# A change to a kernel

A Trainium2 kernel in raw Bass. Each change is traced through the code before it is run; then its result is given, and at the end why.

## The inputs

From the reference program:

~~~python
D_MODEL = 1024
BATCH = 1
SEQ = 256
DEPTH = 4
N_MIXERS = 3
HEAD_DIM = 64
RMS_EPS = 1e-6
SWA_Q_HEADS = D_MODEL // HEAD_DIM
SWA_KV_HEADS = SWA_Q_HEADS // 4
SWA_WINDOW = 128
ROPE_THETA = 150000.0
GLA_HEADS = 4
GLA_DK = D_MODEL // 2
GLA_DV = D_MODEL
GLA_RANK = 16
GLA_TAU = 16.0
GLA_CHUNK = 64
FOX_HEADS = D_MODEL // HEAD_DIM
FOX_BLOCK = 128
D_FF = -(-8 * D_MODEL // (3 * 256)) * 256
DEPTH_2 = 1
MIX_WIDTH = D_MODEL
WIDTH_A = MIX_WIDTH // 2
WIDTH_B = MIX_WIDTH - WIDTH_A
N_HEADS_A = WIDTH_A // HEAD_DIM
DIFF_V_DIM = 2 * HEAD_DIM
N_HEADS_B = WIDTH_B // DIFF_V_DIM
DILATED_PATTERNS = ((128, 1), (512, 4), (2048, 16))
D_FF_2 = 2816
CONV_WIDTH = 3
NUM_BUCKETS = 32
MAX_DISTANCE = 2048
N_BIAS_HEADS = N_HEADS_A + N_HEADS_B
Q_BLOCK = 128
EPS = 1e-6
NEG = -1e30
PROJ_WIDTH = 3 * WIDTH_A + 2 * N_HEADS_B * 2 * HEAD_DIM + WIDTH_B
_drawn_inputs = setup_inputs
def setup_inputs(seed=0):
    out = dict(first_inputs(seed))
    for name, value in second_inputs(seed + 1).items():
        if name != "x":
            out[name + "_2"] = value
    return out
def setup_inputs(seed=0):
    import zlib
    import numpy as np
    out = dict(_drawn_inputs(seed))
    spreads = {}
    factors = {'swa_sinks': 8.0,
     'gla_b_gate': 5.493,
     'gla_head_norm': 4.97,
     'q_norm_a_2': 8.0,
     'k_norm_a_2': 8.0,
     'q_norm_b_2': 6.807,
     'k_norm_b_2': 6.977,
     'lambda_q1_2': 3.159,
     'lambda_k1_2': 2.955,
     'lambda_q2_2': 16.102,
     'lambda_k2_2': 13.156,
     'conv_b_2': 5.098}
    for name, (base, spread) in spreads.items():
        noise = np.random.default_rng([zlib.crc32(name.encode()), seed]).standard_normal(out[name].shape)
        drawn = base * np.exp(spread * noise) if base else spread * noise
        out[name] = __import__('jax').numpy.asarray(drawn.astype(out[name].dtype))
    for name, factor in factors.items():
        out[name] = (out[name] * factor).astype(out[name].dtype)
    return out
~~~

## The kernel

This version passes the check below. Parts that the changes do not touch are left out, as marked.

~~~python
from contextlib import ExitStack
import itertools
import math
import numpy as np
import concourse.bass as bass
from concourse import mybir
F32 = mybir.dt.float32
F32R = mybir.dt.float32r
BF16 = mybir.dt.bfloat16
ACT = mybir.ActivationFunctionType
ALU = mybir.AluOpType
AXX = mybir.AxisListType.X
P = 128
D = 1024
S = 256
C = D // P
FF = 2816
STEPS = FF // 256
UC = 256
UNIT = 2048
RAW = 6
CV = 3
ADA_UNITS = 12
EPS = 1e-6
# ... lines 25 to 30 left out
LAMBDA_INIT = 0.8 - 0.6 * math.exp(0.0)
# ... lines 32 to 45 left out
CST_AT, CST_N = columns([("ones", P), ("ident", P), ("cos", S), ("sin", S), ("perm", P),
# ... lines 47 to 50 left out
CST_NOW = CST_AT["masks"] + 3 * P
# ... lines 52 to 68 left out
        self.final_norm = None
# ... lines 70 to 89 left out
def program(nc, weights, ada, c_in, x_in, cst_in, par_in, w16_in, onehot_in, rows, scratch, out, kinds=KINDS):
    plan = Plan(kinds)
# ... lines 92 to 94 left out
    with ctx:
        def sb(name, shape, dt=F32):
            return ctx.enter_context(nc.sbuf_tensor(name, shape, dt))
        def sem(name):
            return ctx.enter_context(nc.semaphore(name))
        raw = sb("raw", [P, RAW, UNIT])
        whi = sb("whi", [P, CV, UNIT], F32R)
        wlo = sb("wlo", [P, CV, UNIT], F32R)
        adar = sb("adar", [P, 2, UNIT])
        acc = sb("acc", [P, 2, 512])
        X = sb("X", [P, C, S])
        XN = sb("XN", [P, C, S])
        hhi = sb("hhi", [P, C, S], F32R)
        hlo = sb("hlo", [P, C, S], F32R)
        QT = sb("QT", [P, 8, S])
        KT = sb("KT", [P, 8, S])
        SCR = sb("SCR", [P, 6, 512])
        ahi = sb("ahi", [P, 2, 512], F32R)
        alo = sb("alo", [P, 2, 512], F32R)
        CST = sb("CST", [P, CST_N])
# ... lines 115 to 117 left out
        RB = sb("RB", [P, 2, S])
        MOD = sb("MOD", [P, 48 * len(kinds)])
        AFF = sb("AFF", [P, 2, C])
# ... lines 121 to 128 left out
        epsb, epsd, sublns, eps2 = (eps_both[:, i:i + 1] for i in range(4))
        FW = eps_both[:, 4:4 + C]
        nsink = sb("nsink", [P, 32])
        lam = sb("lam", [P, 8])
        EL = RB[:, 0, 0:16]
        zeros = sb("zeros", [16, P], BF16)
# ... lines 135 to 140 stand in the diff
        DIFF = acc[:, 0, :]
        XR, XR_LOG = acc[:, 1, 0:S], acc[:, 1, S:2 * S]
        IB = [0, 1, 4, 5]
        flat_scr = SCR[:].rearrange("p a b -> p (a b)")
        LC = flat_scr[0:16, 0:3 * S].rearrange("p (a b) -> p a b", a=3)
        LCK = alo[:, 1, S:2 * S]
        ALOW = adar[0:16, 1, 1024:1024 + S]
        def cst(name, n, a=0):
            return CST[:, CST_AT[name] + a:CST_AT[name] + a + n]
# ... lines 150 to 155 left out
        def bc(ap, n):
            return ap.unsqueeze(1).to_broadcast([P, n, ap.shape[1]])
        par_in_s, cst_in_s, x_in_s = sem("par_loaded"), sem("cst_loaded"), sem("x_loaded")
        w16_in_s, oh_in_s = sem("w16_loaded"), sem("onehot_loaded")
        cst2_in_s = sem("cst_first_layer_loaded")
# ... lines 161 to 163 left out
        ada_in = [sem(f"ada_loaded{i}") for i in range(2)]
        ada_early = [sem(f"ada_early_loaded{i}") for i in range(4)]
        ada_first = [sem(f"ada_first_layer_loaded{i}") for i in range(2)]
        hi_done, lo_done, pe_unit = sem("hi_split"), sem("lo_split"), sem("unit_multiplied")
        a_turned = sem("act_product_turned")
        y_part, y_copied, y_done = sem("down_rows_summed"), sem("down_rows_copied"), sem("down_bank_done")
        lo_first = sem("second_unit_low_half_first_chunks")
# ... lines 171 to 177 stand in the diff
        t_x, t_sq, t_sum, t_r = (sem("first_tokens_updated"), sem("first_tokens_squares"),
                                 sem("first_tokens_sums"), sem("first_tokens_roots"))
        t_h, t_hi, t_lo = sem("first_tokens_scaled"), sem("first_tokens_hi"), sem("first_tokens_lo")
        x_ready, aff_s = sem("x_updated"), sem("norm_affine")
        bank_read = sem("projection_read")
        aux_in, aux_pe, aux_roots, aux_done = sem("aux_squares"), sem("aux_product"), sem("aux_roots"), sem("aux_done")
# ... lines 184 to 195 left out
        vec_link, act_link = sem("vec_link"), sem("act_link")
        pro_act, pro_vec, pro_pe = sem("prologue_act"), sem("prologue_vec"), sem("prologue_pe")
        rel_ready = sem("bias_table_ready")
        rel_act, rel_vec, rel_pe = sem("bias_rows_copied"), sem("bias_table_low"), sem("bias_rows_ready")
        bias_out, bias_spread = sem("bias_stored"), sem("bias_repeated")
        bias_in = [sem(f"bias_loaded{i}") for i in range(2)]
        bias_add = sem("bias_counted")
# ... lines 203 to 208 stand in the diff
        def adds_to(n):
            return sum({"ffn": 3, "out": 5, "scaled": 3}.get(plan.place[m], 0) for m in range(n))
        def row_banks(s_):
            return PS[:, 2 * (s_ % 2):2 * (s_ % 2) + 2, :]
        def turned_bank(s_):
            return bank[2 * (s_ % 2)]
        def down_rows(t, h):
            return bank[4 + 2 * h + t]
        def down_copy(t, h):
            return SCR[:, (0, 1, 4, 5)[2 * h + t], :]
# ... lines 219 to 291 left out
        GV = (["z", "ls"] + [f"scan{h}" for h in range(4)] + ["dq", "dqc", "qe", "dk", "kd", "qf"]
# ... lines 293 to 295 left out
        GA = (["alow", "abs", "eneg", "ln1p", "el", "eb", "eq", "ek", "ef1", "ef0", "ef3", "ef2", "sq0", "sq1", "ln0", "rt0", "ln1", "rt1"]
              + ["sq2", "sq3", "silu0", "ln2", "rt2", "ln3", "rt3", "silu1"])
        GP = (["alow", "gate", "kt0", "kt1", "at1", "at0", "at3"] + [f"up{c}{h}" for h in range(4) for c in (0, 1)] + ["at2"]
# ... lines 299 to 317 left out
        def step(engine, name, ins):
            names, done = {"act": (GA, g_act), "vec": (GV, g_vec), "pe": (GP, g_pe)}[engine]
            assert names[step_of[engine]] == name
            step_of[engine] += 1
            ins.then_inc(done, 1)
        def gla_act(act, hi, read, root_set):
# ... lines 324 to 326 left out
            def silu(b):
                act.preload_act_table(ACT.Silu)
                act.wait_ge(bank_read, reads[kinds.index("gla"), 9 + 2 * b])
# ... lines 330 to 343 left out
            def out_hi(h):
                for e in range(2):
                    act.wait_ge(g_vec, gv[f"og{h}{e}"])
                    act.activation(mixed("gla", 2 * h + e)[0], G_GATED[h % 2][:, S * e:S * e + S], ACT.Copy).then_inc(o_hi, 1)
# ... lines 348 to 351 left out
            act.wait_ge(ada_mod, LOOP_ADA[kinds.index("gla")])
# ... lines 353 to 356 left out
            act.activation(onehot, acc[0:32, 1, :], ACT.Copy).then_inc(rel_ready, 1)
            act.activation(relhi[:], par("rel", 12)[0:32], ACT.Copy).then_inc(rel_ready, 1)
# ... lines 359 to 361 left out
            act.activation(acc[0:12, 0, :], bank[4][0:12, :], ACT.Copy).then_inc(rel_act, 1)
# ... lines 363 to 515 left out
        def gla_pe(pe, narrow, unit, idle_products):
# ... lines 517 to 584 left out
            pe.wait_ge(bank_read, reads[kinds.index("gla"), 7])
# ... lines 586 to 600 left out
        def _(sp):
            def load_unit(u, add=0, more=0):
                s_ = u % RAW
                loop = not isinstance(add, int)
                src = weights[bass.ds(sp.snap(u + more) if loop else u, 1)].rearrange("a p n -> p (a n)")
                if u >= RAW:
                    v = u - RAW
                    if v in WHOLE:
                        need = v + 1 + 6 * add
                        sp.wait_ge(pe_unit, sp.snap(need) if loop else need)
                    else:
                        need = splits(v) + 6 * add
                        sp.wait_ge(lo_done, sp.snap(need) if loop else need)
                if loop:
                    sp.nop()
                sp.dma_start(raw[:, s_, :], src).then_inc(raw_in[s_], 16)
            def load_ada(a, chunks=(0, 1)):
                loop = not isinstance(a, int)
                for h in chunks:
                    src = ada[bass.ds(sp.snap(2 * a + h) if loop else 2 * a + h, 1)].rearrange("a p n -> p (a n)")
                    if loop or a:
                        need = 4 * (a - 1) + 2 * (h + 1)
                        sp.wait_ge(ada_dot, sp.snap(need) if loop else need)
                    if loop:
                        sp.nop()
# ... lines 626 to 650 stand in the diff
                    if l and i in (3, 8, 11) and (i == 3 or len(mixer_ada(l)) == 3):
                        load_ada(mixer_ada(l)[(3, 8, 11).index(i)])
                f = plan.uffn[l]
                for u in range(plan.uout[l], f):
                    load_unit(u)
                load_unit(f)
                if l == 0:
                    sp.dma_start(CST[:, CST_NOW:], cst_in[:, CST_NOW:]).then_inc(rest_in_s, 16)
                    sp.dma_start(PAR[:, PAR_NOW:], par_in[:, PAR_NOW:]).then_inc(rest_in_s, 16)
                load_unit(f + 1)
                if more_b2(l):
                    sp.wait_ge(ada_dot, 4 * ADA_UNITS * (l + 1))
                    sp.dma_start(CB[:], bass.AP(tensor=c_in.tensor, offset=D, ap=[[0, P], [1, D]])).then_inc(c_in_s, 16)
                more = l + 1 < L
                a0 = LOOP_ADA[l]
                if kind == "gla":
                    sp.wait_ge(g_vec, len(GV))
                with sp.Fori(0, 5) as i:
                    for st in range(2):
                        for j in range(3):
                            load_unit(f + 2 + 3 * st + j, add=i, more=6 * i)
                        if more:
                            load_ada(a0 + 2 * i + st)
                load_unit(f + FFN_UNITS - 1)
                if more:
                    load_unit(plan.uin[l + 1])
                    load_unit(plan.uin[l + 1] + 1)
                    load_ada(a0 + 10, (0,))
                    load_unit(plan.uin[l + 1] + 2)
                    load_ada(a0 + 10, (1,))
            load_unit(U - 1)
            blocks = ((0, 2), (2, 4), (4, 6), (6, 7), (7, 8))
            for a, b in blocks:
                sp.wait_ge(x_ready, 8 * (plan.norms - 1) + b)
                sp.dma_start(out[:, a:b, :], X[:, a:b, :]).then_inc(out_s, 16)
            sp.wait_ge(out_s, 16 * len(blocks))
        @block.gpsimd
        def _(pool):
            for l, kind in enumerate(kinds):
# ... lines 690 to 699 left out
                if kind == "b2":
                    def bias_load(p):
                        if p == 0:
                            pool.wait_ge(bias_spread, 16)
                            pool.wait_ge(ada_dot, 4 * ADA_UNITS * L)
# ... lines 705 to 709 left out
                        for qt in range(2):
                            src = bass.AP(tensor=scratch.tensor, offset=h0 * P * 512 + P - 1 + P * (1 - qt),
                                          ap=[[511, P], [P * 512, nh], [1, S]])
                            dst = adar[:, p % 2, :].rearrange("p (h t s) -> p h t s", h=4, t=2)[:, 0:nh, qt, :]
                            pool.dma_start(dst, src).then_inc(bias_in[p % 2], 16)
# ... lines 715 to 719 left out
                def normalise(p):
# ... lines 721 to 723 left out
                    if kind == "b2":
                        t = t.rearrange("p h (q s) -> p (h q) s", q=2)
                        pool.tensor_tensor(t, t, rd.unsqueeze(2).to_broadcast([P, 4, S]), ALU.mult).then_inc(p_norm, 1)
                    else:
                        (a, b), (c, d) = segments(kind)
                        pool.tensor_tensor(t[:, :, a:b], t[:, :, a:b], rd[:, 0:2].unsqueeze(2).to_broadcast([P, 2, b - a]), ALU.mult)
                        pool.tensor_tensor(t[:, :, c:d], t[:, :, c:d], rd[:, 2:4].unsqueeze(2).to_broadcast([P, 2, d - c]), ALU.mult).then_inc(p_norm, 1)
                def first_ada(a, h):
                    pool.wait_ge(ada_dot, 4 * (a - 1) + 2 * (h + 1))
                    pool.dma_start(adar[:, h, :], ada[bass.ds(2 * a + h, 1)].rearrange("a p n -> p (a n)")).then_inc(ada_first[h], 16)
# ... lines 734 to 744 left out
                if kind == "b2":
# ... lines 746 to 748 left out
                    for k in range(C):
                        pool.tensor_tensor(X[:, k, :], X[:, k, :], XR, ALU.mult).then_inc(x_rooted, 1)
                    for k in range(C):
                        pool.wait_ge(x_rooted, k + 1)
                        pool.tensor_scalar(X[:, k, :], X[:, k, :], par("gain", 1, 8 * plan.final_norm + k), None, ALU.mult).then_inc(x_ready, 1)
# ... lines 754 to 762 left out
        def _(act):
            n_link = [0]
            def link(ins):
                n_link[0] += 1
                ins.then_inc(act_link, 1)
                act.wait_ge(act_link, n_link[0])
            def hi(u, add=0):
                act.wait_ge(raw_in[u % RAW], 16 * (u // RAW + 1) + 16 * add)
                if u >= CV:
                    if isinstance(add, int):
                        if slot_user(u) >= 0:
                            act.wait_ge(pe_unit, slot_user(u) + 1)
                    else:
                        act.wait_ge(pe_unit, u - CV + 1 + 6 * add)
                act.activation(whi[:, u % CV, :], raw[:, u % RAW, :], ACT.Copy).then_inc(hi_done, 1)
# ... lines 778 to 782 left out
            def squares(n, group):
                k, w = SQUARES[group]
                if n == 0:
                    act.wait_ge(x_in_s, 16)
# ... lines 787 to 793 left out
                act.activation(XN[:, k:k + w, :], X[:, k:k + w, :], ACT.Square).then_inc(norm_sq, 1)
            def norm_roots(n):
# ... lines 796 to 798 left out
                root(RB[:, 0, :], RB[:, 1, :], bank[3][:, 0:S], D, eps2 if n == plan.final_norm else epsb).then_inc(norm_r, 1)
            def final_squares(n):
                act.wait_ge(norm_lo, C * (plan.split_norm(n) + 1))
                for k in range(0, C, 2):
                    act.activation(XN[:, k:k + 2, :], X[:, k:k + 2, :], ACT.Square).then_inc(norm_sq, 1 if k < C - 2 else 2)
# ... lines 804 to 806 left out
            def norm_by_tokens(n, l):
                def high(k, h):
                    act.wait_ge(norm_h if h else t_h, C * plan.split_norm(n) + k + 1 if h else C * l + k + 1)
                    act.activation(hhi[:, k, tokens(h)], XN[:, k, tokens(h)], ACT.Identity, bias=MOD[:, 48 * l + 24 + k:48 * l + 25 + k]).then_inc(norm_hi if h else t_hi, 1)
                def roots(h):
                    act.wait_ge(norm_sum if h else t_sum, n + 1 if h else l + 1)
                    root(RB[:, 0, tokens(h)], RB[:, 1, tokens(h)], sum_bank(h), D).then_inc(norm_r if h else t_r, 1)
                squares(n, 3)
                act.wait_ge(t_x, l + 1)
                act.activation(XN[:, C - 1, tokens(0)], X[:, C - 1, tokens(0)], ACT.Square).then_inc(t_sq, 1)
                act.wait_ge(x_ready, 8 * n)
                act.activation(XN[:, C - 1, tokens(1)], X[:, C - 1, tokens(1)], ACT.Square).then_inc(norm_sq, 1)
# ... lines 819 to 824 left out
                    high(k, 1)
            def norm(n, l=None, which=0):
                if which and by_tokens(l):
                    norm_by_tokens(n, l)
                    return
# ... lines 830 to 842 stand in the diff
            for h in range(2):
                act.wait_ge(c_wide, h + 1)
                e = act.activation(CB[:, 512 * h:512 * h + 512], bank[h], ACT.Silu)
            e.then_inc(c_act, 1)
            softmax_set()
            if has_b2:
                act.wait_ge(final_w, 1)
                link(act.activation(FW, FW, ACT.Ln, bias=epsb[:]))
                act.activation(FW, FW, ACT.Exp, scale=0.5)
                act.wait_ge(pro_pe, 1)
                act.activation(lam[:, 2:4], bank[7][:, 0:2], ACT.Exp).then_inc(pro_act, 1)
            act.wait_ge(pro_vec, 2)
            norm_roots(0)
            for l, kind in enumerate(kinds):
# ... lines 857 to 860 left out
                if kind == "b2":
                    norm_roots(plan.final_norm)
                norm(plan.norm[l], l, 0)
                u0 = plan.uin[l]
                f0 = plan.uffn[l]
# ... lines 866 to 871 stand in the diff
                    unit_read(i, (QT[:, 2 * t:2 * t + 2, :], KT[:, 2 * t:2 * t + 2, :], V[:, :, UC * t:UC * t + UC])[i % 3])
                def rope_read(i):
                    a = aux0[l] + aux.index(i)
                    if a >= 2:
                        act.wait_ge(aux_done, a - 1)
                    unit_read(i, two(SCR[:, aux.index(i) % 2, :]))
                def square_read(i):
# ... lines 879 to 881 left out
                    act.wait_ge(pe_unit, u0 + i + 1)
                    act.activation(SCR[:, k % 2, :], bank[unit_bank(kind, i)][:], ACT.Square).then_inc(aux_in, 1)
                def head_root(i):
# ... lines 885 to 888 left out
                    t = SCR[:, 2 + k % 2, :]
# ... lines 890 to 907 left out
                def probs_copy(p):
# ... lines 909 to 913 left out
                    act.activation(probs_t(kind)[:, 0:h, 0:n], PS[:, 2:2 + h, 0:n], ACT.Copy).then_inc(pt_read, 1)
                def mixed_ready(p):
                    if mixed(kind, p)[0].tensor is hhi[:].tensor:
                        act.wait_ge(pe_unit, u0 + IN_UNITS[kind])
                def mixed_hi(p):
                    act.wait_ge(pv_done, pos0[l] + p + 1)
                    if whole_out(l):
                        act.activation(QT[:, p, :], value_bank(p), ACT.Copy).then_inc(o_whole, 1)
                        return
                    mixed_ready(p)
                    act.activation(mixed(kind, p)[0], value_bank(p), ACT.Copy).then_inc(o_hi, 1)
# ... lines 925 to 927 left out
                def diff_root(p):
                    act.wait_ge(d_sum, p + 1)
                    root(RB[:, 0, :], RB[:, 1, :], diff_bank(p), P, epsd).then_inc(d_root, 1)
                def diff_hi(p):
                    act.wait_ge(d_o, p + 1)
                    act.activation(mixed(kind, p)[0], DIFF[:, S:2 * S], ACT.Copy).then_inc(o_hi, 1)
# ... lines 934 to 942 left out
                if kind == "swa":
                    hi(u0 + 2)
                    if l == 0:
                        act.wait_ge(w16_in_s, 16)
                        act.wait_ge(cst2_in_s, 16)
                        act.activation(w16hi[:].rearrange("p a b -> p (a b)"), SCR[:, 4, 0:2 * P], ACT.Copy).then_inc(pro_act, 1)
# ... lines 949 to 991 left out
                if kind == "fox":
                    hi(u0 + 2)
                    act.activation(LCK, LCK.bitcast(F32), ACT.Copy, scale=0.0).then_inc(lc_hi, 1)
                    act.activation(SEL[:], cst("heads", 16), ACT.Copy).then_inc(lc_hi, 1)
# ... lines 996 to 1001 left out
                    act.activation(LC[:, 1, :], LC[:, 1, :], ACT.Ln, bias=1.0).then_inc(lc_act, 1)
# ... lines 1003 to 1005 left out
                    act.activation(LCK[0:16, :], LC[:, 2, :], ACT.Copy).then_inc(lc_hi, 1)
# ... lines 1007 to 1135 left out
                def ffn_gate(s_, add=0):
                    first = isinstance(add, int)
                    if kind == "b2":
                        for h in range(2):
                            act.wait_ge(pe_unit, (f if s_ == 0 else f + 2 + 3 * (s_ - 1)) + h + 1 + 6 * add)
                            if not (first and s_ == 0):
                                act.wait_ge(a32_done, STEPS * l + s_ + 2 * add)
                            for t in range(2):
                                w = PAR_AT["conv"] + 16 * s_ + 8 * h + 4 * t
                                dst = SCR[:, h, 256 * t:256 * t + 256]
# ... lines 1146 to 1150 left out
                        act.activation(SCR[:, 2, :], src, ACT.Silu).then_inc(sg_done, 1)
                    else:
                        act.wait_ge(pe_unit, (f if s_ == 0 else f + 2 + 3 * (s_ - 1)) + 2 + 6 * add)
                        if not (first and s_ == 0):
                            act.wait_ge(a32_done, STEPS * l + s_ + 2 * add)
                        act.activation(two(SCR[:, 2, :]), row_banks(s_)[:, :, 0:S], ACT.Silu).then_inc(sg_done, 1)
                def ffn_hi(s_, add=0):
# ... lines 1158 to 1163 left out
                    act.activation(ahi[:, s_ % 2, :], src, ACT.Copy).then_inc(ahi_done, 1)
                def down_copies(h):
                    for t in range(2):
                        if (h, t) == (1, 1):
                            act.wait_ge(pe_unit, f + FFN_UNITS - 1)
                        else:
                            act.wait_ge(y_part, 3 * l + 2 * h + t + 1)
                        act.activation(down_copy(t, h), down_rows(t, h)[:], ACT.Copy).then_inc(y_copied, 1)
# ... lines 1172 to 1200 left out
        def _(v):
            n_link = [0]
            def link(ins):
                n_link[0] += 1
                ins.then_inc(vec_link, 1)
                v.wait_ge(vec_link, n_link[0])
            def lo(u, add=0):
                v.wait_ge(hi_done, splits(u) + 6 * add)
                v.tensor_tensor(wlo[:, u % CV, :], raw[:, u % RAW, :], whi[:, u % CV, :].bitcast(F32), ALU.subtract).then_inc(lo_done, 1)
            def lo_part(u, part):
                v.wait_ge(hi_done, splits(u))
                half = slice(UNIT // 2 * part, UNIT // 2 * part + UNIT // 2)
                e = v.tensor_tensor(wlo[:, u % CV, half], raw[:, u % RAW, half], whi[:, u % CV, half].bitcast(F32), ALU.subtract)
                e.then_inc(lo_done if part else lo_first, 1)
            def ada_sum(a, h, par_):
                if isinstance(a, int) and 4 <= a < LOOP_ADA[0]:
                    v.wait_ge(ada_first[h], 16 * (a - 4) + 16)
                elif isinstance(a, int) and a in (1, 2):
                    v.wait_ge(ada_early[2 * (a - 1) + h], 16)
                elif isinstance(a, int) and a < 4:
                    v.wait_ge(ada_in[h], 16 + 16 * (a == 3))
                else:
                    v.wait_ge(ada_in[h], 16 * (a - 7))
                if h == 0 and not (isinstance(a, int) and a < 2):
                    v.wait_ge(ada_mod, a - 1)
                for j in range(2):
                    w = adar[:, h, D * j:D * j + D]
                    if isinstance(a, int) and a in (1, 2):
                        w = raw[:, 2 * a + h, D * j:D * j + D]
                    v.tensor_tensor_reduce(out=w, in0=w, in1=CB[:], scale=1.0, scalar=0.0, op0=ALU.mult, op1=ALU.add,
                                           accum_out=AS[:, par_, 2 * h + j:2 * h + j + 1]).then_inc(ada_dot, 1)
            def ada_add(a, par_, col):
                v.wait_ge(ada_dot, 4 * a + 4)
                v.tensor_tensor(MOD[:, bass.ds(col, 4)], AS[:, par_, :], PAR[:, bass.ds(PAR_AT["ada_b"] + col, 4)], ALU.add).then_inc(ada_mod, 1)
            def ada_all(a):
# ... lines 1236 to 1244 stand in the diff
                v.wait_ge(aff_s, 2 * l + which + 1)
                if kinds[l] == "b2" and which == 0:
                    link(v.tensor_tensor(AFF[:, 0, :], AFF[:, 0, :], par("gain", 8, 8 * plan.final_norm), ALU.mult))
            def final_adds(n):
                for k, after in ((4, 5 * n + 5), (2, None), (1, None)):
                    if after:
# ... lines 1251 to 1254 left out
                    v.tensor_tensor(XN[:, 0:k, :], XN[:, 0:k, :], XN[:, k:2 * k, :], ALU.add).then_inc(norm_add, 1)
            added = [0]
            def add_squares(n, a, b, group=None):
                if group:
                    v.wait_ge(norm_sq, 5 * n + group)
                else:
# ... lines 1261 to 1276 stand in the diff
                                           in1=hhi[:, k, :].bitcast(F32), op0=ALU.add, op1=ALU.subtract).then_inc(norm_lo, 1)
# ... lines 1278 to 1285 stand in the diff
                def scaled(k, h):
                    v.scalar_tensor_tensor(out=XN[:, k, tokens(h)], in0=X[:, k, tokens(h)], scalar=AFF[:, 1, k:k + 1], in1=RB[:, 1, tokens(h)],
                                           op0=ALU.mult, op1=ALU.mult).then_inc(norm_h if h else t_h, 1)
                def low(k, h):
                    v.wait_ge(norm_hi if h else t_hi, C * plan.split_norm(n) + k + 1 if h else C * l + k + 1)
                    v.scalar_tensor_tensor(out=hlo[:, k, tokens(h)], in0=XN[:, k, tokens(h)], scalar=MOD[:, 48 * l + 24 + k:48 * l + 25 + k],
                                           in1=hhi[:, k, tokens(h)].bitcast(F32), op0=ALU.add, op1=ALU.subtract).then_inc(norm_lo if h else t_lo, 1)
                for h in range(2):
                    if h:
                        v.wait_ge(norm_r, n + (plan.final_norm is None or n < plan.final_norm))
                    else:
                        v.wait_ge(t_r, l + 1)
                    for k in range(C):
                        scaled(k, h)
                        if k >= 2:
                            low(k - 2, h)
                    low(C - 2, h)
                    low(C - 1, h)
            v.memset(one_row, 1.0).then_inc(pro_vec, 1)
            link(v.memset(zeros[:], 0.0))
            v.memset(eps2[:], EPS * EPS)
            v.memset(epsb[:], EPS).then_inc(pro_vec, 1)
            v.wait_ge(par_in_s, 16)
            if has_b2:
                v.tensor_tensor(FW, par("gain", C, 8 * plan.final_norm), par("gain", C, 8 * plan.final_norm), ALU.mult).then_inc(final_w, 1)
            link(v.tensor_scalar(nsink[:], par("sinks", 32), -1.0, None, ALU.mult))
            link(v.tensor_scalar(sublns[:], par("subln", 1), 1.0 - LAMBDA_INIT, None, ALU.mult))
# ... lines 1313 to 1323 stand in the diff
                affine(l, 0)
# ... lines 1325 to 1340 stand in the diff
                    k = aux.index(i)
                    a = aux0[l] + k
                    rt = two(SCR[:, k % 2, :])
                    turned = two(SCR[:, 2, :])
                    v.wait_ge(aux_pe, a + 1)
                    v.tensor_tensor(rt, rt, bc(cst("cos", S), 2), ALU.mult)
                    link(v.tensor_tensor(turned, two(aux_bank(kind, k)[:]), bc(cst("sin", S), 2), ALU.mult))
                    dst = QT[:, 2 * k - 2:2 * k, :] if k else KT[:, 0:2, :]
                    v.tensor_tensor(dst, rt, turned, ALU.add).then_inc(aux_done, 1)
                    v.wait_ge(aux_done, a + 1)
                def head_norm(i):
                    k, t = aux.index(i), i // 3
                    v.wait_ge(aux_roots, k + 1)
                    v.wait_ge(bank_read, reads[l, i])
                    x = (QT, KT)[i % 3][:, 2 * t:2 * t + 2, :].rearrange("p a b -> p (a b)")
                    v.scalar_tensor_tensor(out=x, in0=x, scalar=par("qkn", 1, i % 3 + 2 * (t < 2)), in1=SCR[:, 2 + k % 2, :],
                                           op0=ALU.mult, op1=ALU.mult).then_inc(aux_done, 1)
                def mask_max(p):
# ... lines 1359 to 1363 left out
                    elif p >= 2:
# ... lines 1365 to 1395 left out
                def recips(p):
# ... lines 1397 to 1400 left out
                    if not is_diff(kind, p):
                        v.reciprocal(rd, den).then_inc(att_den, 1)
# ... lines 1403 to 1414 left out
                def mixed_lo(p):
                    v.wait_ge(o_hi, halves0(l) + p + 1)
                    h, w = mixed(kind, p)
                    v.tensor_tensor(w, value_bank(p), h.bitcast(F32), ALU.subtract).then_inc(o_lo, 1)
# ... lines 1419 to 1424 left out
                def diff_lo(p):
# ... lines 1426 to 1428 left out
                    v.tensor_tensor(w, DIFF[:, S:2 * S], h.bitcast(F32), ALU.subtract).then_inc(o_lo, 1)
                if l == 0:
                    v.wait_ge(cst2_in_s, 16)
                    v.wait_ge(pro_act, 1 + has_b2)
                    v.tensor_tensor(w16lo[:].rearrange("p a b -> p (a b)"), SCR[:, 4, 0:2 * P], w16hi[:].rearrange("p a b -> p (a b)").bitcast(F32), ALU.subtract).then_inc(pro_vec, 1)
# ... lines 1434 to 1649 left out
                v.wait_ge(pe_unit, plan.uout[l] + OUT_UNITS)
                if by_tokens(l):
                    for h in range(2):
                        k = C - 1
                        v.scalar_tensor_tensor(out=X[:, k, tokens(h)], in0=out_bank(OUT_UNITS - 1, 1)[:, tokens(h)], scalar=MOD[:, 48 * l + 16 + k:48 * l + 17 + k],
                                               in1=X[:, k, tokens(h)], op0=ALU.mult, op1=ALU.add).then_inc(x_ready if h else t_x, 1)
# ... lines 1656 to 1669 left out
                def ffn_act(s_, add=0):
                    if kind == "b2":
                        for h in range(2):
# ... lines 1673 to 1676 left out
                            for tap in range(2):
                                for t in range(2):
                                    w = PAR_AT["conv"] + 16 * s_ + 8 * h + 4 * t + (0 if tap == 0 else 2) + 32 * add
                                    src = b[:, t, 0:S - 1] if tap == 0 else b[:, t, 1:S]
                                    dst = d[:, t, 1:S] if tap == 0 else d[:, t, 0:S - 1]
                                    if tap:
                                        v.wait_ge(cv_vec, base + 1 + t)
                                    v.scalar_tensor_tensor(out=dst, in0=src, scalar=PAR[:, bass.ds(w, 1)], in1=dst, op0=ALU.mult, op1=ALU.add).then_inc(cv_vec, 1)
# ... lines 1685 to 1691 left out
                    if kind == "b2":
                        v.tensor_tensor(SCR[:, 3, :], val, SCR[:, 2, :], ALU.mult).then_inc(a32_done, 1)
                    else:
                        v.tensor_tensor(two(SCR[:, 3, :]), val, two(SCR[:, 2, :]), ALU.mult).then_inc(a32_done, 1)
                def act_lo(s_, add=0):
                    v.wait_ge(ahi_done, STEPS * l + s_ + 1 + 2 * add)
                    src = SCR[:, 3, :] if kind == "b2" else turned_bank(s_)[:]
                    v.tensor_tensor(alo[:, s_ % 2, :], src, ahi[:, s_ % 2, :].bitcast(F32), ALU.subtract).then_inc(alo_done, 1)
# ... lines 1700 to 1732 left out
                for k in range(8):
# ... lines 1734 to 1737 left out
                    else:
                        v.wait_ge(pe_unit, f + FFN_UNITS)
                    v.scalar_tensor_tensor(out=X[:, k, :], in0=down_bank(k), scalar=MOD[:, 48 * l + 40 + k:48 * l + 41 + k],
                                           in1=X[:, k, :], op0=ALU.mult, op1=ALU.add).then_inc(x_ready, 1)
# ... lines 1742 to 1749 left out
        def _(pe):
# ... lines 1751 to 1759 left out
            def project(u, b, token_major=False, middle=None):
# ... lines 1761 to 1772 left out
                m.then_inc(pe_unit, 1)
            def idle_products(n, b):
                full = CST[:].bitcast(BF16)
                for _ in range(n):
                    pe.matmul(bank[b][:], full[:, 0:P], full[:, 0:512], start=True, stop=True)
            def warm(idle, cleared=()):
                full = CST[:].bitcast(BF16)
                none = full[:, 2 * (CST_AT["masks"] + 3 * P):2 * (CST_AT["masks"] + 3 * P) + P]
                for b in cleared:
                    pe.matmul(bank[b][:], none, none[:, 0:1].to_broadcast([P, 512]), start=True, stop=True)
                idle_products(idle, 0)
            def project_pair(u, before, idle=0, source=lambda c: (hhi[:, c, :], hlo[:, c, :]), high=None, cleared=(), first_low=None):
                warm(idle, cleared)
                for b in range(2):
                    pe.matmul(bank[b][:], zeros[:], zeros[:, 0:1].to_broadcast([16, 512]), start=True, stop=True)
# ... lines 1788 to 1792 left out
                if high:
                    high()
                    for b in range(2):
                        for t in range(2):
                            for a in range(2):
                                pe.matmul(bank[b][:, S * t:S * t + S], ws[a][:, (u + b) % CV, P * t:P * t + P], source(0)[0], start=False, stop=False, skip_group_check=True)
                    before(0)
                    for b in range(2):
                        for t in range(2):
                            pe.matmul(bank[b][:, S * t:S * t + S], whi[:, (u + b) % CV, P * t:P * t + P], source(0)[1], start=False, stop=False, skip_group_check=True)
                for c in range(1 if high else 0, C):
                    before(c)
                    if first_low and c == C // 2:
                        unit_ready(u + 1)
                    for b in range(2):
                        for t in range(2):
                            m = split_product(bank[b][:, S * t:S * t + S], lambda a: ws[a][:, (u + b) % CV, UC * c + P * t:UC * c + P * t + P],
                                              lambda x: source(c)[x], False, c == C - 1)
# ... lines 1811 to 1830 stand in the diff
                    if c in (6, 7):
                        pe.wait_ge(norm_sq, 5 * n + c - 2)
                    elif plan.place[n] == "ffn":
                        pe.wait_ge(norm_add, adds_to(n) + c // 2 + 1)
                    elif plan.place[n] == "out":
                        pe.wait_ge(norm_add, adds_to(n) + 5)
                    elif c % 2 == 0:
                        pe.wait_ge(norm_sq, 5 * n + c // 2 + 1)
                    m = pe.matmul(bank[3][:, 0:S], ones, XN[:, c, :], start=(c == 0), stop=(c == C - 1))
                m.then_inc(norm_sum, 1)
            def first_high(m):
                def high():
                    pe.wait_ge(norm_hi, C * m + 1)
                return high
            def norm_parts(m):
                def before(c):
                    pe.wait_ge(norm_lo, C * m + c + 1)
# ... lines 1848 to 1852 left out
            pe.wait_ge(cst_in_s, 16)
            if has_b2:
                pe.wait_ge(pro_vec, 3)
                pe.matmul(bank[7][:, 0:2], ones, lam[:, 0:2], start=True, stop=True).then_inc(pro_pe, 1)
            for l, kind in enumerate(kinds):
                sum_squares(plan.final_norm if kind == "b2" else plan.norm[l])
# ... lines 1859 to 1864 left out
                def unit(i, middle=None):
                    if kind == "gla":
                        pe.wait_ge(bank_read, reads[l, i - 2])
                    elif i >= 3:
                        pe.wait_ge(bank_read, reads[l, {3: 0, 4: 1}.get(i, i - 2)])
                    project(u0 + i, unit_bank(kind, i), i in VALUE_UNITS[kind], middle)
                def aux_product(i):
                    k = aux.index(i)
                    a = aux0[l] + k
                    if kind == "swa":
                        pe.wait_ge(bank_read, reads[l, i])
# ... lines 1876 to 1885 left out
                    pe.matmul(aux_bank(kind, k)[:], w, SCR[:, k % 2, :], start=True, stop=True).then_inc(aux_pe, 1)
                def scores(p):
                    t = p // 2
                    if kind == "fox":
                        pe.wait_ge(bank_read, reads[l, 3 * t + 1])
# ... lines 1891 to 1928 left out
                def values(p):
                    pe.wait_ge(pt_read, pos0[l] + p + 1)
                    if kind == "swa":
                        pe.wait_ge(bank_read, reads[l, 2])
                        if p < 3:
                            pe.wait_ge(aux_done, aux0[l] + 3 + p)
                    else:
                        pe.wait_ge(bank_read, reads[l, 3 * (p // 2) + 2])
# ... lines 1937 to 1968 left out
                def out_part(p):
                    u = plan.uout[l]
                    if p == 0:
                        pe.wait_ge(bank_read, reads[l, IN_UNITS[kind] - 1])
# ... lines 1973 to 1975 left out
                    for b in range(2):
                        for t in range(2):
                            m = mixed_part(u + b, p, out_bank(b, t), t, p == 0 and t == 0, p == PAIRS - 1)
                        if p == PAIRS - 1:
                            m.then_inc(pe_unit, 1)
# ... lines 1981 to 1987 left out
                if l == 0:
                    pe.wait_ge(cst2_in_s, 16)
# ... lines 1990 to 2169 left out
                def first_rows(u, m):
                    unit_ready(u)
                    for t in range(2):
                        done, low, n = (norm_hi, norm_lo, C * m) if t else (t_hi, t_lo, C * l)
# ... lines 2174 to 2290 left out
def pack(i, kinds, source):
# ... lines 2292 to 2295 left out
    units, ada, ada_b, gains = [], [], [], []
# ... lines 2297 to 2365 left out
~~~

## The check

Each version is built for the chip and then run in the instruction-level simulator with its race detector on. The run must end, and the outputs must be finite and agree with the reference within bounds. A version can fail by a data race, a semaphore race, a deadlock, NaN or inf, wrong values, a read of memory that it has not written, or a refusal by the build. The simulator fills memory that was never written with NaN and refuses most reads of bytes that still belong to an earlier tile. The race detector takes semaphore waits and drains, with what follows from them, as order. Queue order serves between TensorE's matmuls and transposes, except in the row-tile case below; on another engine it does not order a compute instruction's write after an earlier compute instruction's read, whatever the distance. It also counts as data races, when nothing orders them, two engines on one PSUM bank and 32-partition quadrant, reads included; two matmuls from different row tiles of one tiling mode into one bank and quadrant; and two Pool instructions in which different Q7 cores both read or both write the same 16 partitions, the cores being counted from each operand's start partition. A wait on an engine's compute instruction covers its earlier compute instructions. Most reads of SBUF or PSUM bytes last written under another tensor's name are refused, padding included.

## Change 1, to the kernel above

~~~diff
--- before.py
+++ after.py
@@ -135,6 +135,7 @@
         rel_both = sb("rel_both", [32, 24], F32R)
         relhi, rello = rel_both[:, 0:12], rel_both[:, 12:24]
         onehot = alo[0:32, 0, :]
+        shift_cols = RB[:, 0, S - 4:S]
         V = XN[:].rearrange("p c s -> p (c s)").rearrange("p (t n) -> p t n", t=2)
         PS = ctx.enter_context(nc.psum_tensor("PS", [P, 8, 512], F32))
         bank = [PS[:, i, :] for i in range(8)]
@@ -171,7 +172,6 @@
         c_in_s, c_act = sem("c_loaded"), sem("c_silu")
         ada_dot, ada_mod = sem("ada_rows_dotted"), sem("ada_ready")
         norm_sq, norm_sum, norm_r = sem("norm_squares"), sem("norm_sums"), sem("norm_roots")
-        norm_whole = sem("first_norm_whole")
         norm_h, norm_hi, norm_lo = sem("norm_scaled"), sem("norm_hi"), sem("norm_lo")
         final_w, x_root, x_rooted = sem("final_weights"), sem("final_root"), sem("x_times_root")
         norm_add, out_half = sem("squares_added"), sem("last_out_block_half")
@@ -203,6 +203,8 @@
         out_s = sem("stored")
         has_b2 = "b2" in kinds
         LOOP_ADA = [ADA_UNITS * (l + 1) - (2 if l < 2 else 0) for l in range(L)]
+        def first_of(a):
+            return (2, 3, 0, 1)[a]
         def mixer_ada(l):
             return range(LOOP_ADA[l - 1] + STEPS, LOOP_ADA[l]) if l else range(4, LOOP_ADA[0])
         SQUARES = ((0, 2), (2, 2), (4, 2), (6, 1), (7, 1))
@@ -626,25 +628,28 @@
                     sp.dma_start(adar[:, h, :], src).then_inc(ada_in[h], 16)
             sp.dma_start(c_row, c_in[0:1, :]).then_inc(c_in_s, 16)
             sp.dma_start(PAR[:, 0:PAR_NOW], par_in[:, 0:PAR_NOW]).then_inc(par_in_s, 16)
+            sp.dma_start(CST[:, 0:2 * P], cst_in[:, 0:2 * P]).then_inc(cst_in_s, 16)
+            sp.dma_start(X[:], x_in).then_inc(x_in_s, 16)
+            def first_half(dst, k, done):
+                k = 2 * first_of(k // 2) + k % 2
+                sp.dma_start(dst, ada[k:k + 1].rearrange("a p n -> p (a n)")).then_inc(done, 16)
             for h in range(2):
-                sp.dma_start(adar[:, h, :], ada[h:h + 1].rearrange("a p n -> p (a n)")).then_inc(ada_in[h], 16)
-            for k in range(4):
-                sp.dma_start(raw[:, 2 + k, :], ada[2 + k:3 + k].rearrange("a p n -> p (a n)")).then_inc(ada_early[k], 16)
-                if k == 1:
-                    sp.dma_start(CST[:, 0:2 * P], cst_in[:, 0:2 * P]).then_inc(cst_in_s, 16)
-            sp.dma_start(X[:], x_in).then_inc(x_in_s, 16)
+                first_half(adar[:, h, :], h, ada_in[h])
+            for k in range(2):
+                first_half(raw[:, 2 + k, :], 2 + k, ada_early[k])
+            load_unit(0)
+            load_unit(1)
+            for k in range(2, 4):
+                first_half(raw[:, 2 + k, :], 2 + k, ada_early[k])
             for h in range(2):
                 sp.wait_ge(ada_dot, 2 * (h + 1))
-                sp.dma_start(adar[:, h, :], ada[6 + h:7 + h].rearrange("a p n -> p (a n)")).then_inc(ada_in[h], 16)
-            load_unit(0)
-            load_unit(1)
-            sp.wait_ge(ada_dot, 6)
-            load_unit(2)
-            sp.dma_start(CST[:, 2 * P:CST_NOW], cst_in[:, 2 * P:CST_NOW]).then_inc(cst2_in_s, 16)
-            sp.dma_start(SCR[:, 4, 0:2 * P], w16_in).then_inc(w16_in_s, 16)
-            for k in range(3, 6):
+                first_half(adar[:, h, :], 6 + h, ada_in[h])
+            for k in range(2, 6):
                 sp.wait_ge(ada_dot, 2 * (k + 1))
                 load_unit(k)
+                if k == 3:
+                    sp.dma_start(SCR[:, 4, 0:2 * P], w16_in).then_inc(w16_in_s, 16)
+                    sp.dma_start(CST[:, 2 * P:CST_NOW], cst_in[:, 2 * P:CST_NOW]).then_inc(cst2_in_s, 16)
             for l, kind in enumerate(kinds):
                 for i in range(3 if l else 6, IN_UNITS[kind]):
                     load_unit(plan.uin[l] + i)
@@ -830,13 +835,8 @@
                 if n and plan.place[n] != "scaled":
                     norm_roots(n)
                 if n == 0:
-                    for k in range(C):
-                        act.wait_ge(norm_h, k + 1)
-                        act.activation(XN[:, k, :], XN[:, k, :], ACT.Identity, bias=MOD[:, k:k + 1]).then_inc(norm_whole, 1)
-                    for k in range(C):
-                        act.wait_ge(norm_whole, k + 1)
-                        act.activation(hhi[:, k, :], XN[:, k, :], ACT.Copy).then_inc(norm_hi, 1)
-                elif n != plan.final_norm:
+                    act.wait_ge(ada_mod, 4)
+                if n != plan.final_norm:
                     for k in range(C):
                         act.wait_ge(norm_h, C * plan.split_norm(n) + k + 1)
                         act.activation(hhi[:, k, :], XN[:, k, :], ACT.Identity, bias=MOD[:, 48 * l + 24 * which + k:48 * l + 24 * which + k + 1]).then_inc(norm_hi, 1)
@@ -866,6 +866,12 @@
                 aux = aux_units.get(kind, [])
                 def unit_read(i, dst, scale=1.0):
                     act.wait_ge(pe_unit, u0 + i + 1)
+                    if l == 0 and i < 2:
+                        link(act.activation(shift_cols[:, 2 * i:2 * i + 2], bank[3][:, 2 * i:2 * i + 2], ACT.Copy))
+                        for t in range(2):
+                            e = act.activation(dst[:, t, :], bank[i][:, S * t:S * t + S], ACT.Identity, bias=shift_cols[:, 2 * i + t:2 * i + t + 1])
+                        e.then_inc(bank_read, 1)
+                        return
                     act.activation(dst, two(bank[unit_bank(kind, i)][:]), ACT.Copy, scale=scale).then_inc(bank_read, 1)
                 def triple_read(i):
                     t = i // 3
@@ -1236,9 +1242,9 @@
                 for h in range(2):
                     ada_sum(a, h, a % 2)
             def ada_read(a):
-                ada_add(a, a % 2, 4 * a)
+                ada_add(a, a % 2, 4 * (first_of(a) if a < 4 else a))
             def affine(l, which):
-                v.wait_ge(ada_mod, ADA_UNITS * l + (3 if which == 0 else 9) + 1)
+                v.wait_ge(ada_mod, ADA_UNITS * l + (3 if which == 0 else 9) + 1 if l or which else 2)
                 sc = MOD[:, 48 * l + 8 + 24 * which:48 * l + 16 + 24 * which]
                 v.scalar_tensor_tensor(out=AFF[:, which, :], in0=sc, scalar=1.0, in1=par("gain", 8, 8 * plan.norm[l] + 8 * which),
                                        op0=ALU.add, op1=ALU.mult).then_inc(aff_s, 1)
@@ -1261,16 +1267,19 @@
                     v.wait_ge(norm_add, added[0])
                 added[0] += 1
                 v.tensor_tensor(XN[:, a, :], XN[:, a, :], XN[:, b, :], ALU.add).then_inc(norm_add, 1)
+            def lambdas():
+                if has_b2:
+                    v.wait_ge(pro_act, 1)
+                    link(v.tensor_tensor(lam[:, 4:5], lam[:, 3:4], lam[:, 2:3], ALU.subtract))
+                    link(v.tensor_scalar(lam[:, 5:6], lam[:, 4:5], -LAMBDA_INIT, None, ALU.add))
+                    link(v.tensor_scalar(lam[:, 4:5], lam[:, 5:6], -1.0, 1.0, ALU.mult, ALU.max))
+                    link(v.tensor_tensor(lam[:, 4:5], lam[:, 4:5], lam[:, 5:6], ALU.max))
+                    link(v.reciprocal(lam[:, 6:7], lam[:, 4:5]))
+                    link(v.tensor_tensor(lam[:, 7:8], lam[:, 6:7], lam[:, 5:6], ALU.mult))
+                    link(v.tensor_scalar(epsd[:], lam[:, 6:7], lam[:, 6:7], EPS, ALU.mult, ALU.mult))
+                    link(v.tensor_scalar(epsd[:], epsd[:], 1e-36, None, ALU.max))
             def norm(n, l=None, which=0):
                 v.wait_ge(norm_r, n + (plan.final_norm is None or n < plan.final_norm))
-                if n == 0:
-                    for k in range(C):
-                        v.scalar_tensor_tensor(out=XN[:, k, :], in0=X[:, k, :], scalar=AFF[:, 0, k:k + 1], in1=RB[:, 1, :],
-                                               op0=ALU.mult, op1=ALU.mult).then_inc(norm_h, 1)
-                    for k in range(C):
-                        v.wait_ge(norm_hi, k + 1)
-                        v.tensor_tensor(hlo[:, k, :], XN[:, k, :], hhi[:, k, :].bitcast(F32), ALU.subtract).then_inc(norm_lo, 1)
-                    return
                 def low(k):
                     v.wait_ge(norm_hi, C * plan.split_norm(n) + k + 1)
                     v.scalar_tensor_tensor(out=hlo[:, k, :], in0=XN[:, k, :], scalar=MOD[:, 48 * l + 24 * which + k:48 * l + 24 * which + k + 1],
@@ -1278,8 +1287,17 @@
                 for k in range(C):
                     v.scalar_tensor_tensor(out=XN[:, k, :], in0=X[:, k, :], scalar=AFF[:, which, k:k + 1], in1=RB[:, 1, :],
                                            op0=ALU.mult, op1=ALU.mult).then_inc(norm_h, 1)
-                    if k >= 2:
+                    if k >= 2 and n:
                         low(k - 2)
+                if n == 0:
+                    lambdas()
+                    ada_all(2)
+                    ada_read(2)
+                    ada_all(3)
+                    ada_read(3)
+                    v.wait_ge(ada_mod, 4)
+                    for k in range(C - 2):
+                        low(k)
                 low(C - 2)
                 low(C - 1)
             def norm_by_tokens(n, l):
@@ -1313,11 +1331,10 @@
             lq = par("lam", 4).rearrange("p (a b) -> p a b", b=2)
             v.tensor_tensor(lam[:, 0:2], lq[:, :, 0], lq[:, :, 1], ALU.mult).then_inc(pro_vec, 1)
             v.wait_ge(c_act, 1)
-            for a in range(4):
-                ada_all(a)
-                if a >= 1:
-                    ada_read(a - 1)
-            ada_read(3)
+            ada_all(0)
+            ada_all(1)
+            ada_read(0)
+            ada_read(1)
             for l, kind in enumerate(kinds):
                 if l == 0:
                     v.wait_ge(x_in_s, 16)
@@ -1325,16 +1342,6 @@
                 norm(plan.norm[l], l, 0)
                 if l:
                     ada_read(LOOP_ADA[l - 1] + 10)
-                elif has_b2:
-                    v.wait_ge(pro_act, 1)
-                    link(v.tensor_tensor(lam[:, 4:5], lam[:, 3:4], lam[:, 2:3], ALU.subtract))
-                    link(v.tensor_scalar(lam[:, 5:6], lam[:, 4:5], -LAMBDA_INIT, None, ALU.add))
-                    link(v.tensor_scalar(lam[:, 4:5], lam[:, 5:6], -1.0, 1.0, ALU.mult, ALU.max))
-                    link(v.tensor_tensor(lam[:, 4:5], lam[:, 4:5], lam[:, 5:6], ALU.max))
-                    link(v.reciprocal(lam[:, 6:7], lam[:, 4:5]))
-                    link(v.tensor_tensor(lam[:, 7:8], lam[:, 6:7], lam[:, 5:6], ALU.mult))
-                    link(v.tensor_scalar(epsd[:], lam[:, 6:7], lam[:, 6:7], EPS, ALU.mult, ALU.mult))
-                    link(v.tensor_scalar(epsd[:], epsd[:], 1e-36, None, ALU.max))
                 u0 = plan.uin[l]
                 aux = aux_units.get(kind, [])
                 def rope(i):
@@ -1811,20 +1818,28 @@
                         if c == C - 1:
                             m.then_inc(pe_unit, 1)
             def whole_pair():
-                idle_products(8, 0)
-                pe.wait_ge(ada_dot, 16)
+                for n in (4, 6, 8):
+                    idle_products(7, 0)
+                    pe.wait_ge(ada_dot, n)
                 idle_products(3, 0)
+                for b in (0, 1, 3):
+                    if b == 3:
+                        pe.wait_ge(norm_r, 1)
+                    pe.matmul(bank[b][:], zeros[:], zeros[:, 0:1].to_broadcast([16, 512]), start=True, stop=True)
                 for b in range(2):
-                    pe.matmul(bank[b][:], zeros[:], zeros[:, 0:1].to_broadcast([16, 512]), start=True, stop=True)
                     pe.wait_ge(raw_in[b], 16)
-                for c in range(C):
-                    pe.wait_ge(norm_whole, c + 1)
-                    for b in range(2):
+                    for c in range(C):
+                        pe.wait_ge(norm_h, c + 1)
                         for t in range(2):
-                            m = pe.matmul(bank[b][:, S * t:S * t + S], raw[:, b, UC * c + P * t:UC * c + P * t + P], XN[:, c, :],
+                            pe.matmul(bank[b][:, S * t:S * t + S], raw[:, b, UC * c + P * t:UC * c + P * t + P], XN[:, c, :],
+                                      start=False, stop=c == C - 1, skip_group_check=True)
+                pe.wait_ge(ada_mod, 4)
+                for b in range(2):
+                    for t in range(2):
+                        for c in range(C):
+                            m = pe.matmul(bank[3][:, 2 * b + t:2 * b + t + 1], raw[:, b, UC * c + P * t:UC * c + P * t + P], MOD[:, c:c + 1],
                                           start=False, stop=c == C - 1, skip_group_check=True)
-                        if c == C - 1:
-                            m.then_inc(pe_unit, 1)
+                    m.then_inc(pe_unit, 1)
             def sum_squares(n):
                 parts = {"ffn": (0, 2, 6, 4, 7), "out": (0, 6, 7)}.get(plan.place[n], range(C))
                 for c in parts:
~~~

### Trace

1. Hunks in order.
- `shift_cols = RB[:, 0, S - 4:S]`: columns 252 to 255 of RB row 0.
- `norm_whole` removed; `first_of` maps 0,1,2,3 to 2,3,0,1.
- SP prologue: CST head and X earlier; ada halves permuted; `load_unit(0)`, `load_unit(1)` earlier; loop k=2..5; w16 and CST tail after k=3.
- ACT `norm`, n=0: in-place XN bias and copy removed; `ada_mod >= 4`, then the general hhi loop.
- ACT `unit_read`, l=0, i<2: reads bank 3 into `shift_cols`, then bank i with bias.
- DVE: `ada_read` column permuted; `affine(0,0)` waits `ada_mod >= 2`; `lambdas()` and ada 2, 3 moved inside `norm(0)`; general `low`.
- PE `whole_pair`: waits `ada_dot` 4, 6, 8; zeroes banks 0, 1, 3; products on unshifted XN; shift products into bank 3 columns 0 to 3.

2. Do the permuted loads match the columns? `first_half` k=0,1 gives ada 4,5 (unit 2) into adar; k=2,3 gives ada 6,7 (unit 3) into raw 2,3; loop k=2,3 passes 4,5, giving ada 0,1 into raw 4,5; k=6,7 gives ada 2,3 into adar. `ada_sum` for a=1 reads `raw[:, 2+h]`, a=2 reads `raw[:, 4+h]`. `ada_read` columns: a=0 to 8, a=1 to 12, a=2 to 0, a=3 to 4. `affine(0,0)` reads MOD 8 to 15; the conditional expression yields 2, which is those two adds. Shift columns 0 to 7 are complete at `ada_mod = 4`. Data and columns agree.

3. SP waits. `ada_dot` counts 4 per unit: adar row 0 done at 2, row 1 at 4, raw 2 at 6, raw 3 at 8, raw 4 at 10, raw 5 at 12. Reloads of adar wait 2 and 4; `load_unit(k)` waits 6, 8, 10, 12 for k=2..5. Each matches. `ada_in[h]` gets its second 16 only after `ada_dot` shows the first was consumed, so the waits 16 and 32 are unambiguous.

4. AS reuse. a=2 uses `AS[:, 0]`, read by `ada_read(0)`; `ada_sum` h=0 waits `ada_mod >= a - 1 = 1`. a=3 waits 2, covering `ada_read(1)`. `ada_add` waits `ada_dot >= 4a+4`: 4, 8, 12, 16, in issue order. Closed by those lines.

5. Cycle search. DVE order: ada 0, 1, reads, `affine`, `norm_r >= 1`, eight scaled ops, `lambdas` (`pro_act >= 1`), ada 2, 3, `ada_mod >= 4`, `low(0..7)`. ACT increments `pro_act` before `norm_roots(0)`, needing only `pro_pe`, issued by PE before `sum_squares`. ACT then waits `ada_mod >= 4`, reached without ACT. PE waits `ada_dot` 4, 6, 8, `norm_r` 1, `raw_in[0..1]`, `norm_h` 1..8, `ada_mod` 4; none depends on `pe_unit`. SP's w16 and `cst2` loads need `ada_dot >= 8` only. No cycle forms. Counts: `norm_hi` and `norm_lo` still receive 8 each, `pe_unit` 2.

6. Bank 3, root against zeroing. `norm_roots(0)` reads `bank[3][:, 0:S]` and increments `norm_r`; the zero matmul for b=3 stands behind `pe.wait_ge(norm_r, 1)`. Ordered. That matmul has `start=True` over all 512 columns and 128 partitions, so the `start=False` shift products add onto zero. The same holds for banks 0 and 1. Operands are fp32 SBUF, MOD column `[128, 1]` as moving operand, K=128.

7. Bank 3, ACT read of unit 0 against PE writes of unit 1. PE runs b=0: 16 matmuls into columns 0 and 1, the last carrying `pe_unit` to 1. Then b=1: 16 matmuls into columns 2 and 3, with no wait between, `pe_unit` to 2 at the end. ACT `unit_read(0)` does `act.wait_ge(pe_unit, u0 + 0 + 1)`; SP loads the first input units as 0 and 1, so u0=0 and the wait is for 1. It then reads `bank[3][:, 0:2]` on all 128 partitions. Is this read ordered after the b=1 writes? The printed wait covers only matmuls up to the end of b=0. Is it ordered before them? PE waits on nothing from ACT there. The Trainium skill, page "PSUM — Partial Sum Buffer", states that two engines on one bank and quadrant collide even on disjoint columns, and the check counts this as a data race.

8. Could an earlier ACT wait already cover `pe_unit >= 2`? In the printed swa start, `hi(u0 + 2)` has u=2 < CV=3, so it skips the `pe_unit` wait. The printed `hi(u)` waits `slot_user(u) + 1` only if `slot_user(u) >= 0`; units 0 and 1 are multiplied straight from raw and occupy no whi slot. `slot_user` and the order of the swa reads (lines 949 to 991) are left out. On the printed lines the only guard is `pe_unit >= 1`, which leaves the pair unordered. In the passing code bank 0 and bank 1 were separate, so this wait sufficed; the shared bank 3 is new.

9. Unit 1's read: waits `pe_unit >= 2`, after all shift products; reads columns 2 and 3. Closed against `whole_pair`. Later PE writers of bank 3 wait `bank_read` in `unit` only for i >= 3; `unit_bank` and `aux_bank` are left out.

10. `shift_cols`. RB row 0 was written by the root under the name RB; ACT overwrites four columns after `norm_r` is known through `pe_unit` (PE waited `norm_r >= 1`). The bias read follows `link`, which waits `act_link`. i=0 and i=1 use separate columns. DVE reads RB row 1 in `norm`. The next root's write follows these reads via `bank_read` chains, partly left out.

11. XN and V. V aliases XN. PE reads XN after `norm_h`; ACT hhi reads XN after `norm_h`, MOD after `ada_mod >= 4`; DVE `low(k)` waits `norm_hi`, and `v.wait_ge(ada_mod, 4)` orders MOD. A V write follows unit 2, which uses hlo and hence `norm_lo`. Removed block: its `norm_whole` waits guarded the in-place write, which is gone. `affine` to the scaled ops rests on `aff_s`, unchanged.

12. Banks 0 and 1 against the Silu reads: `idle_products` writes bank 0 first; `sum_squares(0)` and earlier PE waits precede it as before, and `norm_sq` ordering relative to Silu is left out. `ada_dot >= 4` follows `c_act`, so bank 1's zeroing is ordered. The first idle burst stood ahead of the `ada_dot` wait before the change too; its closing line is unprinted.

13. Values: W^T(XN) plus W^T(shift) per output feature, added as a partition bias per half t, equals the former product; the dropped `scale` matters only if units 0 or 1 passed one, which is left out.

14. Weighing. Counts, cycles and layouts close. The fault that follows from printed lines is step 7: ACT reads bank 3 at `pe_unit >= 1` while PE's b=1 matmuls write the same bank, unordered on every schedule. It is met right after the prologue, before any value comparison. The forecast is a PSUM bank conflict reported as a data race.

Verdict before the run: it fails with a data race (chance of passing: 17 in 100).

### Result

The version failed with a data race.

~~~text
PsumBankConflict: PSUM bank conflict (core 0): Activation READ(PS) and the earlier PE WRITE(PS) both use PSUM bank 3, partitions 0-31, and nothing orders them: the earlier instruction is PE instruction #97 and engine Activation is only synchronized with PE instructions through #86.
Prior Instruction I-5355 :  PE Matmult out=[dt.float32@PS_set+1539:[[4096, 128], [1, 1]]] in=[dt.float32@MOD_set+2:[[240, 128], [1, 1]], dt.float32@raw_set+2688:[[12288, 128], [1, 128]]] start_tensor_calc=False stop_tensor_calc=False tile_size=(128, 128) tile_position=(0, 0) 
Current Instruction I-1120 : ACT Activation wait:S[unit_multiplied]>=1 out=[dt.float32@RB_set+252:[[512, 128], [1, 2]]] in=[dt.float32@PS_set+1536:[[4096, 128], [1, 2]], 0, 1, 0] func=ActivationFunctionType.Copy  update:S[act_link]++1
~~~

## Trying a fix

Step 7 holds: PE #97 is the b=1, t=1, c=2 product into PS+1539, while ACT is synchronized only through #86, b=0's last. The copy needs `pe_unit` at 2; taking all four columns once also leaves bank 3 unread after the first `bank_read`.

~~~diff
--- before.py
+++ after.py
@@ -868,5 +868,7 @@
                     act.wait_ge(pe_unit, u0 + i + 1)
                     if l == 0 and i < 2:
-                        link(act.activation(shift_cols[:, 2 * i:2 * i + 2], bank[3][:, 2 * i:2 * i + 2], ACT.Copy))
+                        if i == 0:
+                            act.wait_ge(pe_unit, u0 + 2)
+                            link(act.activation(shift_cols, bank[3][:, 0:4], ACT.Copy))
                         for t in range(2):
                             e = act.activation(dst[:, t, :], bank[i][:, S * t:S * t + S], ACT.Identity, bias=shift_cols[:, 2 * i + t:2 * i + t + 1])
~~~

The second `pe_unit` increment follows every shift product, so the copy then meets no write of `whole_pair`. That increment needs nothing from ACT's reads, so no deadlock forms. Unit 1 uses columns already linked, since the failing wait for 1 shows unit 0 read first. The main risk is a left-out PE writer of bank 3, such as `unit_bank` for unit 2, or another use of RB's last columns; it is moderate. Chance of passing: 77 in 100.

The patched version passed the check.

The run bears out the cause: with the wait for `pe_unit` at `u0 + 2` ahead of the single copy, the fault is gone; the version was not run on a chip. Neither the wait nor the four-column copy was tested alone. Bank 3 is not unread after the first `bank_read`: later norms read `bank[3][:, 0:S]`; only the shift columns are finished with. Unit 0's read gives up its overlap with unit 1's shift products, which a bank per unit would keep. The forecast left `unit_bank` open.

## Why change 1 failed

The rule is in the Trainium skill, page "PSUM — Partial Sum Buffer": two engines on one bank and quadrant collide even on disjoint columns. Before the change there were no shift columns, and the two units used separate banks 0 and 1, so one `pe_unit` count per unit was enough.

By that page, a chip raises `PSUM_COLLISION` when the accesses overlap, and the reader can get wrong data (not run).

The trace in hindsight. Step 7 decided it and names the reported pair. Two clauses of step 5 are false. ACT's first `pro_act` increment needs more than `pro_pe`, since it also stands behind `act.wait_ge(c_wide, h + 1)` and `act.wait_ge(final_w, 1)`. And `ada_mod >= 4` is not reached without ACT: its third and fourth increments stand behind DVE's waits for `norm_r >= 1` and `pro_act >= 1`, both of which ACT raises, though before its own wait for `ada_mod`. The step's conclusion, no cycle, holds, because the patched version has the same waits and its run ended. Step 8 left open whether an earlier ACT wait in left-out lines covered `pe_unit >= 2`; the message settles that none did.

Steps 8, 9, 10, 12 and 13 rested partly on left-out lines. The patched version leaves the places of steps 12 and 13 unchanged, so the check raises nothing there. It fills all of `shift_cols` in one copy, and the later uses of RB in step 10 passed with it. It drops unit 1's own read of bank 3, so step 9's open point, that read against later PE writers, was not tested.

To carry over. When a change packs the outputs of two separately signalled matmul groups into different columns of one PSUM bank and quadrant, check that another engine's read of the first group is ordered after the last write of the second, or before its first write. Otherwise the groups need different banks or quadrants.
